# A change to a kernel

A Trainium2 kernel in Tile. Each change is traced through the code before it is run; then its result is given, and at the end why.

## The inputs

From the reference program:

~~~python
D_MODEL = 1024
BATCH = 1
SEQ = 512
DEPTH = 2
DEC_BATCH = 8
DEC_SEQ = 1
PAST_LEN = 2048
PAGE_SIZE = 128
N_A_LAYERS = DEPTH // 2
N_B_LAYERS = DEPTH - N_A_LAYERS
POOL_WINDOWS = (2, 4, 8, 16)
N_POOL_GROUPS = len(POOL_WINDOWS)
POOL_GROUP = D_MODEL // N_POOL_GROUPS
POOL_BUF = max(POOL_WINDOWS) - 1
N_HEADS = 16
N_KV = 4
HPG = N_HEADS // N_KV
HEAD_DIM = D_MODEL // N_HEADS
ROT_DIM = HEAD_DIM // 4
ROPE_THETA = 500000.0
L_CMP = 32
STRIDE = 16
CMP_PARTS = L_CMP // STRIDE
CMP_HIDDEN = 2 * HEAD_DIM
L_SEL = 64
SEL_RATIO = L_SEL // STRIDE
N_SEL = 16
WINDOW = 512
N_BRANCH = 3
D_FF = 4 * D_MODEL
NSA_QBLOCK = 32
RMS_EPS = 1e-6
NEG_INF = -1e30
FORCE_SCORE = 1e9
kernel_name = 'yoco_pool_nsa_step'
_drawn_inputs = setup_inputs
def setup_inputs(seed: int = 0) -> dict:
    key = jax.random.key(seed)
    ks = jax.random.split(key, 24)
    f32 = jnp.float32
    n_pages = PAST_LEN // PAGE_SIZE
    n_used = DEC_BATCH * n_pages
    n_pool = n_used + max(1, n_used // 4)
    win_buf = min(WINDOW, PAST_LEN)
    def nrm(k, shape, s=1.0):
        return jax.random.normal(k, shape, f32) * s
    page_table = jax.random.permutation(ks[6], n_pool)[:n_used].reshape(DEC_BATCH, n_pages).astype(jnp.int32)
    return {
        'x_prompt': nrm(ks[0], (BATCH, SEQ, D_MODEL)),
        'x_sample': nrm(ks[1], (DEC_BATCH, DEC_SEQ, D_MODEL)),
        'state_pool': nrm(ks[2], (N_A_LAYERS, DEC_BATCH, POOL_BUF, D_MODEL)),
        'cache_cmp_kv': nrm(ks[3], (n_pool, PAGE_SIZE, 2, N_KV, HEAD_DIM)),
        'cache_sel_kv': nrm(ks[4], (n_pool, PAGE_SIZE, 2, N_KV, HEAD_DIM)),
        'state_win_kv': nrm(ks[5], (DEC_BATCH, win_buf, 2, N_KV, HEAD_DIM)),
        'page_table': page_table,
        'norm_mix': 1.0 + nrm(ks[7], (DEPTH, D_MODEL), 0.05),
        'norm_ffn': 1.0 + nrm(ks[8], (DEPTH, D_MODEL), 0.05),
        'pool_w': nrm(ks[9], (N_A_LAYERS, N_POOL_GROUPS, POOL_GROUP, POOL_GROUP), POOL_GROUP ** -0.5),
        'pool_scale': 1.0 + nrm(ks[10], (N_A_LAYERS, D_MODEL), 0.1),
        'w_qg': nrm(ks[11], (N_B_LAYERS, D_MODEL, N_HEADS * HEAD_DIM + N_HEADS * N_BRANCH), D_MODEL ** -0.5),
        'w_o': nrm(ks[12], (N_B_LAYERS, N_HEADS * HEAD_DIM, D_MODEL), (N_HEADS * HEAD_DIM) ** -0.5),
        'norm_kv': 1.0 + nrm(ks[13], (D_MODEL,), 0.05),
        'w_kv': nrm(ks[14], (D_MODEL, N_BRANCH * 2 * N_KV * HEAD_DIM), D_MODEL ** -0.5),
        'cmp_pe': nrm(ks[15], (L_CMP, 2, HEAD_DIM), 0.1),
        'cmp_w1': nrm(ks[16], (2, L_CMP, HEAD_DIM, CMP_HIDDEN), (L_CMP * HEAD_DIM) ** -0.5),
        'cmp_w2': nrm(ks[17], (2, CMP_HIDDEN, HEAD_DIM), CMP_HIDDEN ** -0.5),
        'mlp_up': nrm(ks[18], (DEPTH, D_MODEL, D_FF), D_MODEL ** -0.5),
        'mlp_down': nrm(ks[19], (DEPTH, D_FF, D_MODEL), D_FF ** -0.5),
        'norm_final': 1.0 + nrm(ks[20], (D_MODEL,), 0.05),
    }
def setup_inputs(seed=0):
    import zlib
    import numpy as np
    out = dict(_drawn_inputs(seed))
    spreads = {}
    factors = {'cache_sel_kv': 3.282, 'cmp_pe': 3.359}
    for name, (base, spread) in spreads.items():
        noise = np.random.default_rng([zlib.crc32(name.encode()), seed]).standard_normal(out[name].shape)
        drawn = base * np.exp(spread * noise) if base else spread * noise
        out[name] = __import__('jax').numpy.asarray(drawn.astype(out[name].dtype))
    for name, factor in factors.items():
        out[name] = (out[name] * factor).astype(out[name].dtype)
    return out
~~~

## The kernel

This version passes the check below. Parts that the changes do not touch are left out, as marked.

~~~python
import concourse.bass as bass
import concourse.tile as tile
from concourse import mybir
from concourse.bass import ds
F32 = mybir.dt.float32
F32R = mybir.dt.float32r
BF16 = mybir.dt.bfloat16
I32 = mybir.dt.int32
AF = mybir.ActivationFunctionType
OP = mybir.AluOpType
AX = mybir.AxisListType
PSUM = bass.MemoryType.PSUM
# ... lines 13 to 17 left out
CT = 8
# ... lines 19 to 44 left out
    def __init__(self, eng, cost, run, after=(), bufs=(), due=1e9, lag=0.2, bias=0.0):
        self.bias = bias
        self.eng, self.cost, self.run, self.due, self.lag = eng, cost, run, due, lag
        self.after, self.bufs, self.end = [o for o in after if o], bufs, None
        for b in bufs:
            b.users.append(self)
def emit(ops, rings, taken=()):
# ... lines 52 to 64 left out
    def start(o):
# ... lines 66 to 71 left out
        for b in o.bufs:
            old = turns[b.kind]
            if b in old:
                continue
            x = len(old) + want.get(b.kind, 0) - rings[b.kind]
            want[b.kind] = want.get(b.kind, 0) + 1
            if x >= 0:
                for u in old[x].users:
# ... lines 80 to 110 left out
    after = None
# ... lines 112 to 114 left out
def trunk(tc, a, o):
# ... lines 116 to 501 left out
            V.scalar_tensor_tensor(d[:, :, 0:T], s[:, :, 16:], 1.0 / w, u[:, :, 16:16 + T], op0=OP.mult, op1=OP.subtract)
            r = pu.tile([P, 2, DB], F32, name="wr", bufs=1)
            V.tensor_reduce(r, us[:, c, :, 16 - w:], axis=AX.X, op=OP.add)
            V.scalar_tensor_tensor(d[:, :, T:], r, 1.0 / w, u[:, :, 16 + T:], op0=OP.mult, op1=OP.subtract)
        return ([lambda: rows(0), lambda: rows(1)] + [lambda lev=lev: level(lev) for lev in range(gi + 1)]
                + [means, lambda: (S.activation(xn[:, c, 0], box["d"], AF.Copy), lo_of(xn[:, c, 1], box["d"], xn[:, c, 0]))])
    def mm_tile():
        return st["mm"].tile([P, 2, 512], F32, name="mm", bufs=2)
    st["mm"] = pmm
    def gemm_job(w, xs, post, koff=0, m=128, load=True, kind="w"):
        box = {}
        def pe():
            box["ps"] = mm_tile()
            gemm(box["ps"], w, xs() if callable(xs) else xs, koff, m)
        extra = dict(loads=[(kind, w.load)], prep=w.split, free_prep={kind: 1}) if load else {}
        posts = post if isinstance(post, list) else [post]
        return Job(pe=pe, post=[f and (lambda f=f: f(box["ps"])) for f in posts], **extra)
    pool_w = [W(a["pw"][i]) for i in range(2)]
    def pool_post(ct):
        def post(ps):
            V.scalar_tensor_tensor(halves(h[:, ct]), view(ps), gv[:, 6, ct:ct + 1], halves(h[:, ct]), op0=OP.mult, op1=OP.add)
        return post
    def pool_unit(ct):
        gi = ct // 2
        xs = (lambda: [(xn[:, 2 * gi + k, 0], xn[:, 2 * gi + k, 1]) for k in range(2)])
        j = gemm_job(pool_w[ct // 4], xs, pool_post(ct), koff=2 * (ct % 4), load=(ct % 4 == 0))
        if ct % 2:
            j.post.append(lambda: [f for c in (ct - 1, ct) for f in (scaled(2, c), sq_acc(c))])
        return j
    def consts():
        V.tensor_copy(masks, cst[:, 256:640])
        V.tensor_copy(identb, ident)
    def squares(cts):
        for c in cts:
            t = pu.tile([P, 2, 16 + T], F32, name="ws", bufs=2) if c < 2 else pu.tile([P, 2, NT], F32, name="wd", bufs=2)
            S.activation(t[:, :, 0:NT], h[:, 2 * c:2 * c + 2], AF.Square)
            first_sq.append(t)
    jobs.append(pe_bias(0))
    jobs[-1].prep = lambda: split_w1(0)
    units = iter([pool_unit(ct) for ct in range(CT)])
    steps = iter([lambda: squares((0, 1)), lambda: squares((2, 3))] + [f for gi in range(4) for f in pool_steps(gi)])
    for c in LAYER:
        if c == "K":
            jobs += take(1)
        elif c == "n":
            jobs.append(first_norm())
        elif c == "u":
            jobs.append(next(units))
        else:
            p, f = jobs[-1].post, next(steps)
            if isinstance(p, list):
                p.append(f)
            else:
                jobs[-1].post = lambda p=p, f=f: (p and p(), f())
    def open_f():
        consts()
        close("pu")
        pool("pf")
    def mlp_jobs(l, filler, done, before=lambda: None):
        ap, kind = {}, "w2" if l else "w"
        def open_a():
            ap["p"] = pool("ap")
            if l:
                open_x()
        at = {}
        def up_post(f):
            def post(ps):
                r = tmp()
                V.scalar_tensor_tensor(halves(r), view(ps), 0.0, halves(rn), op0=OP.max, op1=OP.mult)
                t = ap["p"].tile([P, 2, NT], F32R, name="at", bufs=8)
                S.activation(t[:, 0], r, AF.Square)
                V.tensor_mul(r, r, r)
                lo_of(t[:, 1], r, t[:, 0])
                at[f] = t
            return post
        def down_post(q, ct):
            def post(ps):
                V.tensor_add(halves(h[:, ct]), halves(h[:, ct]), view(ps))
                if q == 3:
                    done(ct)
            return post
        js, units = [], []
        for q in range(4):
            if l and q:
                js += [j for i in range(4) for j in seven_jobs(q, i, at, ap)]
            for f in range(8 if not (l and q) else 0):
                js.append(gemm_job(W(a["up"][l, 8 * q + f]), xpairs, up_post(8 * q + f), kind=kind))
                if not l and q in (1, 2):
                    js[-1].after = lambda x=("wink", "winv")[q - 1], b=f: S.dma_start(o[x][b], a_in[x][b])
                if q == f == 0:
                    js[-1].post.insert(0, None)
                    js[-1].after = lambda: (before(), open_a())
                    units.append(js[-1])
                    js.append(norm_job())
                else:
                    units.append(js[-1])
                if l and 1 <= f <= 4:
                    units[-1].post[0] = lambda x=units[-1].post[0], ct=2 * f - 2: (x(), [normed(c) for c in (ct, ct + 1)])
                js += filler()
            for ct in range(CT):
                xs = (lambda q=q: [(at[8 * q + k][:, 0], at[8 * q + k][:, 1]) for k in range(8)])
                if l and q == 3:
                    continue
                js.append(gemm_job(W(a["down"][l, q, ct]), xs, down_post(q, ct), kind=kind))
                units.append(js[-1])
                if l and not q and ct < 7:
                    js[-1].post[0] = lambda x=js[-1].post[0], ct=ct: (x(), moving(ct))
                js += filler()
        if l:
            js.append(Job(hook=open_z))
            js += last_quarter(xs)
        else:
            steps = [sum_steps(n) for n in range(48)]
            for j, old, new in zip(units[4:], [()] + steps, [x[:1] for x in steps] + [()]):
                j.post.append(lambda fs=(*old[1:], *new[:1]): [f() for f in fs])
        js.append(Job(hook=lambda: close(*["wz"] * l, "ap")))
        return js
    def sum_steps(n):
        pair, j = divmod(n, 4)
        box = {}
        def load():
            box["w"] = pools["pf"][1].tile([P, 2, 2, 128], F32, name="sraw", bufs=1)
            src = a["up"][1, 8 + 2 * pair:10 + 2 * pair].rearrange("f p (h j) n -> p f h j n", h=2)[:, :, :, j]
            for f in range(2):
                G.dma_start(box["w"][:, f], src[:, f])
        def add():
            w, x = box["w"], pools["pf"][1].tile([P, 4, 128], F32, name="sout", bufs=1)
            box["x"] = x
            V.tensor_tensor(x[:, 0], w[:, 1, 0], w[:, 1, 1], op=OP.add)
            V.tensor_tensor(x[:, 1], w[:, 0, 0], w[:, 1, 0], op=OP.subtract)
            V.tensor_tensor(x[:, 2], x[:, 0], w[:, 0, 0], op=OP.subtract)
            V.tensor_tensor(x[:, 3], w[:, 0, 1], x[:, 2], op=OP.subtract)
        def store():
            G.dma_start(sums[pair].rearrange("p (s j) n -> p s j n", j=4)[:, :, j], box["x"])
        return load, add, store
    sv = {}
    def open_x():
        xs = pool("xs")
        sv["X"] = xs.tile([P, 7, 2, 4, NH], F32R, name="X")
        sv["xt"] = con.tile([P, CT, NT], F32, name="h")
        sv["n"] = 0
    def open_z():
        close("xs")
        pool("wz")
    def normed(ct):
        V.scalar_tensor_tensor(sv["xt"][:, ct], h[:, ct], gv[:, 3, ct:ct + 1], rn, op0=OP.mult, op1=OP.mult)
    def moving(i):
        x = sv["xt"].rearrange("p (k c) (h n) -> p k h c n", k=2, h=2)
        B = [[x[:, k, i] for i in range(2)] for k in range(2)]
        if i == 3:
            V.tensor_tensor(B[0][0], B[0][1], B[0][0], op=OP.subtract)
        elif i == 4:
            V.tensor_tensor(B[0][1], B[1][1], B[0][1], op=OP.subtract)
        elif i == 5:
            V.tensor_tensor(B[1][1], B[1][1], B[0][0], op=OP.subtract)
        elif i == 6:
            V.tensor_tensor(B[1][0], B[1][0], B[1][1], op=OP.subtract)
        src = (B[0][0], B[1][0], B[1][1], B[0][0], B[0][1], B[1][1], B[1][0])[i]
        S.activation(sv["X"][:, i, 0], src, AF.Copy)
        lo_of(sv["X"][:, i, 1], src, sv["X"][:, i, 0])
    def ring():
        n = sv["n"]
        sv["n"] += 1
        if n % 4 < 2:
            return [wp.tile([P, 8, 128], F32R, name=x, bufs=2) for x in ("whi", "wlo")]
        if n == 2:
            sv["dead"] = con.tile([P, 4, 2, NT], F32R, name="h").rearrange("p t z n -> p t (z n)")
        return [sv["dead"][:, 2 * (n % 4 - 2) + i, 0:1024].rearrange("p (k n) -> p k n", n=128) for i in range(2)]
    def seven_jobs(q, i, at, ap):
        f = 8 * q + 2 * i
        box = {}
        class D:
            def __init__(self, src, n=8):
                self.src, self.n = src, n
            def load(self):
                self.raw = wp.tile([P, 8, 128], F32, name="wraw", bufs=3)
                nc.sync.dma_start(self.raw[:, 0:self.n], self.src)
            def split(self):
                if self.n == 8:
                    self.hi, self.lo = ring()
                else:
                    self.hi, self.lo = (pools["xs"][1].tile([P, 4, 128], F32R, name=x) for x in ("dhi", "dlo"))
                S.activation(self.hi, self.raw[:, 0:self.n], AF.Copy)
                lo_of(self.lo, self.raw[:, 0:self.n], self.hi)
        s_ = sums[4 * (q - 1) + i].rearrange("p (g k) n -> p g k n", g=2)
        S13, A1, S24, A22 = D(s_[:, 0]), D(a["up"][1, f]), D(s_[:, 1]), D(a["up"][1, f + 1][:, 4:8], 4)
        def small(name):
            return pools["xs"][1].tile([P, NH], F32, name=name)
        def times(w, k0, x, out, first=True, last=True):
            for k in range(4):
                for wt, part in ((w.hi, 0), (w.hi, 1), (w.lo, 0)):
                    TE.matmul(out, wt[:, k0 + k], sv["X"][:, x, part, k], start=(first and k == 0 and wt is w.hi and part == 0),
                              stop=(last and k == 3 and wt is w.lo), skip_group_check=True)
        def pe5():
            t, u = mm_tile(), None
            box["c"], box["a"] = t[:, 0, 0:NH], t[:, 1, 0:NH]
            times(S13, 0, 3, box["c"])
# ... lines 699 to 749 left out
    def last_quarter(xs):
# ... lines 751 to 771 left out
        def norm(i):
# ... lines 773 to 788 left out
            steps = [lambda c=c: rows(c) for c in range(0, CT, 2)]
            return Job(pe=pe, post=[lambda: (post(), [f() for f in steps])] if i else [post] + steps)
# ... lines 791 to 955 left out
    for x, d in zip(k, KV_LATER):
# ... lines 957 to 978 left out
    def q_steps(t):
# ... lines 980 to 991 left out
        def new():
# ... lines 993 to 1001 left out
        return evac, turn, high, new, low
    def q_post(t):
        evac, turn, high, new, low = q_steps(t)
        return [lambda ps: (evac(ps), turn(V if Q_ROPE[t] else G)), lambda ps: (high(0), high(1), new()), lambda ps: (low(0), low(1))]
# ... lines 1006 to 1131 left out
    for x, d in zip(qs[:-1], Q_LATER):
# ... lines 1133 to 1461 left out
    def attend(wos):
        ops = []
        def op(eng, cost, run, after=(), bufs=(), **kw):
            ops.append(Op(eng, cost, run, after, bufs, **kw))
            return ops[-1]
        def last_queries():
            _, turn, high, new, low = last_q
            x = op("DVE", 4.0, lambda: None)
            x = op("DVE", 1.2, lambda: turn(V), [x], lag=0.3)
            ends = [op("POOL", 0.53, new, [x])]
# ... lines 1472 to 1478 left out
        taken, pbuf, before, turn = [], {}, None, {}
# ... lines 1480 to 1521 left out
        def pe_op(w, cost, run, after=(), bufs=(), **kw):
# ... lines 1523 to 1547 left out
        new = op("DVE", 0.26, post, [a], [tok])
        tok = Buf("sv")
        pe, copy, steps = sc_imp()
        a = pe_op(0.5, 0.43, pe, [cs], [tok])
        imp = a = op("DVE", 0.4, copy, [a], [tok])
        for f, cost in zip(steps, (0.9, 1.07, 1.07, 1.5, 1.07, 1.4)):
# ... lines 1554 to 1576 left out
        wsc = soft(2, [maxes[8], maxes[9], new])
        for c in range(8):
            keys(c)
        ssc = soft(1, [maxes[c] for c in range(8)] + [new])
# ... lines 1581 to 1755 left out
~~~

## The check

Each version is built for the chip and then run in the instruction-level simulator with its race detector on. The run must end, and the outputs must be finite and agree with the reference within bounds. A version can fail by a data race, a semaphore race, a deadlock, NaN or inf, wrong values, a read of memory that it has not written, or a refusal by the build. The simulator fills memory that was never written with NaN and refuses most reads of bytes that still belong to an earlier tile. Tile gives a tile its slot at its first write; tiles of one tag take their slots in the order in which the code first writes them, while other ready work may be reordered; a deadlock over slots is found when the kernel is built. The race detector takes semaphore waits and drains, with what follows from them, as order. Queue order serves between TensorE's matmuls and transposes, except in the row-tile case below; on another engine it does not order a compute instruction's write after an earlier compute instruction's read, whatever the distance. It also counts as data races, when nothing orders them, two engines on one PSUM bank and 32-partition quadrant, reads included; two matmuls from different row tiles of one tiling mode into one bank and quadrant; and two Pool instructions in which different Q7 cores both read or both write the same 16 partitions, the cores being counted from each operand's start partition. A wait on an engine's compute instruction covers its earlier compute instructions. Most reads of SBUF or PSUM bytes last written under another tensor's name are refused, padding included.

## Change 1, to the kernel above

~~~diff
--- before.py
+++ after.py
@@ -612,7 +612,7 @@
             js += last_quarter(xs)
         else:
             steps = [sum_steps(n) for n in range(48)]
-            for j, old, new in zip(units[4:], [()] + steps, [x[:1] for x in steps] + [()]):
+            for j, old, new in zip([], [()] + steps, [x[:1] for x in steps] + [()]):
                 j.post.append(lambda fs=(*old[1:], *new[:1]): [f() for f in fs])
         js.append(Job(hook=lambda: close(*["wz"] * l, "ap")))
         return js
~~~

### Trace

1. The diff has one hunk, in `mlp_jobs`, on the branch for `l == 0`. The first argument of `zip` changes from `units[4:]` to `[]`. The loop body appends to `j.post` a lambda that runs parts of `sum_steps(n)`. The objects touched are the tags `sraw` and `sout` of pool `pf` (one buffer each), the DRAM tensor `sums`, and the Pool-queue DMAs that load and store them.

2. Trip count before the change. `steps` has 48 triples `(load, add, store)`. `[()] + steps` has 49 entries and `[x[:1] for x in steps] + [()]` has 49. `units` for `l == 0` holds 4 × (8 + 8) = 64 jobs, so `units[4:]` has 60 and the zip ends at 49. First trip: old `()`, new `(load0,)`, so `fs = (load0,)`. Middle trip, index 24: old is triple 23 and new is `(load24,)`, so `fs = (add23, store23, load24)`. Last trip, index 48: `fs = (add47, store47)`. All 48 stores were issued.

3. Trip count after the change. `zip([], ...)` yields nothing, so no `load`, `add` or `store` from `sum_steps` is ever called. `sum_steps(n)` itself only builds closures: `divmod(n, 4)` and `box = {}`, with no tile and no DMA. No instruction of the precomputation is traced.

4. Who else writes `sums`? The printed writer is `G.dma_start(sums[pair].rearrange("p (s j) n -> p s j n", j=4)[:, :, j], box["x"])` within `store`. Pairs run 0 to 11 and j runs 0 to 3, so this covered 12 pairs with 16 slices each (s in 0..3, j in 0..3). The declaration of `sums` is in omitted lines; its name and its use as a store target computed from `a["up"]` show it as scratch that the kernel fills. No printed line gives it other contents.

5. Who reads `sums`? `seven_jobs` has `s_ = sums[4 * (q - 1) + i].rearrange("p (g k) n -> p g k n", g=2)`, then `S13 = D(s_[:, 0])` and `S24 = D(s_[:, 1])`. Calls come from `if l and q: js += [j for i in range(4) for j in seven_jobs(q, i, at, ap)]`, so l = 1, q = 1, 2, 3 and i = 0..3: indices 0 (q=1, i=0), 5 (q=2, i=1) and 11 (q=3, i=3). These are exactly the 12 pairs that `store` filled.

6. Is the read live? `D.load` issues `nc.sync.dma_start(self.raw[:, 0:self.n], self.src)` with n = 8. `split` then reads `raw` through `S.activation(self.hi, ...)` and `lo_of`, and `pe5` runs `times(S13, 0, 3, box["c"])`, a matmul on S13. The printed `pe5` uses S13, so the operand is not an idle one. Whether each job's load is attached lies in omitted lines 699 to 749, but `S13.hi` is assigned only in `split`, which needs `self.raw` from `load`. The load of S13 must therefore happen for `pe5` to trace at all.

7. Could the build object first? Are tags `sraw` and `sout` required elsewhere? `open_f` still opens `pf` through `pool("pf")`; these tags simply lose their tiles, so space shrinks: `sraw` 2·2·128·4 = 2048 bytes and `sout` 4·128·4 = 2048 bytes per partition. A pool that loses tags asks for less room. Other users of `pf` are in omitted lines or unaffected. No space problem follows.

8. Could a missing wait open a race? The removed blocks carried waits between VectorE adds and the Pool-queue loads and stores, and between the `sums` stores and the later Sync-queue loads. With the stores gone, the Sync loads have no writer to race with. Other transfers, such as the `wink`/`winv` copies attached with `js[-1].after`, do not name `sums`, `sraw` or `sout`, and Tile derives waits for the remaining accesses itself. No semaphore is counted by hand in the printed lines.

9. What does the load then meet? `sums` in DRAM holds memory that nobody wrote. The check fills such memory with NaN. The question is whether the run is reported as a read of unwritten memory or as NaN. The stated behaviour is that the simulator fills memory never written with NaN and refuses reads of bytes belonging to an earlier tile. If `sums` is a DRAM scratch tensor with no earlier owner, the refusal has nothing to name, though the listed outcome "read of memory never written" describes the cause directly. The DMA would copy NaN into `wraw`, and the first ScalarE copy or matmul would show it.

10. Forecast: failure is certain on every schedule, since all 12 pairs are read and none is written. The first thing met is the Sync load of `sums[0]`, before any arithmetic. The cause is a read of memory that was never written, with NaN in the values as the close rival label.

Verdict before the run: it reads memory that it has not written, or goes out of bounds (chance of passing: 2 in 100).

### Result

The version produced NaN or inf.

~~~text
NonfiniteError: sums0_69 has 131072 nan elements, 100%
~~~

## Trying a fix

Steps 3, 5 and 9 found it. The empty `zip` drops every store, so `sums0_69` is still NaN when read. Its 131072 elements match one `S13` or `S24` source, 128 × 8 × 128. The 48 triples must run before layer 1 reads `sums`; here they do so without riding on `units`.

~~~diff
--- before.py
+++ after.py
@@ -613,6 +613,5 @@
         else:
             steps = [sum_steps(n) for n in range(48)]
-            for j, old, new in zip([], [()] + steps, [x[:1] for x in steps] + [()]):
-                j.post.append(lambda fs=(*old[1:], *new[:1]): [f() for f in fs])
+            js.append(Job(hook=lambda: [f() for x in steps for f in x]))
         js.append(Job(hook=lambda: close(*["wz"] * l, "ap")))
         return js
~~~

One hook after the layer 0 units issues all 48 loads, adds and stores, filling the 12 pairs before layer 1 reads them. Each triple finishes its uses of `sraw` and `sout` before the next claims them, so one buffer each suffices. The units stay free of these steps. The risk is that `pf` is closed, or the hook handled differently, in left-out lines; the existing closing hook makes this unlikely. Chance of passing: 83 in 100.

The patched version passed the check.

The pass confirms that running the 48 triples before layer 1 fills `sums`; the patched version was not run on a chip. This cures the fault and keeps the steps off `units`, but gives up spreading them among those jobs in the code's order. The other place is the `zip` itself: `units[8:]` still has 56 jobs for 49 trips (not run). That `pf` is still open at the hook was a guess at left-out lines, which the pass supports.

## Why change 1 failed

The deciding rule, that memory never written is filled with NaN, comes from the check's description. Before the change, `units[4:]` protected these lines: its 60 jobs outlast the 49 trips, so all 48 stores were traced before layer 1 read `sums`. By the code, a chip would multiply whatever bytes the scratch held, giving wrong results.

The trace in hindsight. The failure and its cause were forecast correctly, but the outcome was named as a read of unwritten memory, with NaN as the close rival; the result was NaN. Steps 3 and 5 decided it: no store is traced while indices 0 to 11 are read.

Step 9 missed in "the first ScalarE copy or matmul would show it": the message names the `sums` tensor itself, so the NaN was found in the source and not in a later result.

The result settles step 4's open doubt: no omitted line filled the part of `sums` that was reported. Step 6 left the load attachment to omitted lines but closed it by `split` needing `self.raw`. The patched version, which restores the stores and leaves every read in place, passed.

To carry over. When a change empties or shortens a `zip` or list that schedules precomputation, list every buffer its callbacks write and look for readers that remain, scratch DRAM included.
